# A change to a kernel

A Trainium2 kernel in raw Bass. Each change is traced through the code before it is run; then its result is given, and at the end why.

## The inputs

From the reference program:

~~~python
D_MODEL = 1024
BATCH = 1
SEQ = 2048
DEPTH = 1
GRID_W = 64
CTX_LEN = 256
N_HEADS = 8
N_KV_HEADS = 2
HEAD_DIM = 64
WINDOW = 128
BLOCK = 128
ROPE_BASE = 10000.0
M_HEADS = 4
M_DIM = 128
CHUNK = 128
CONV_W = 3
ATT_WIDTH = N_HEADS * HEAD_DIM
KV_WIDTH = N_KV_HEADS * HEAD_DIM
M_WIDTH = M_HEADS * M_DIM
MIX_WIDTH = ATT_WIDTH + M_WIDTH
IN_SPLITS = (ATT_WIDTH, KV_WIDTH, KV_WIDTH, M_WIDTH, M_WIDTH, M_WIDTH, M_WIDTH, 4 * M_HEADS)
IN_COLS = sum(IN_SPLITS)
N_EXPERTS = 16
EXPERT_FF = 512
CAPACITY = 2
EPS = 1e-6
NEG = -1e30
f32 = jnp.float32
D_MIX = D_MODEL
ATTN_HEADS = 4
QK_NOPE_DIM = 128
QK_ROPE_DIM = 64
QK_HEAD_DIM = QK_NOPE_DIM + QK_ROPE_DIM
V_HEAD_DIM = 128
ATTN_WIDTH = ATTN_HEADS * V_HEAD_DIM
Q_LORA_RANK = 256
KV_LORA_RANK = 128
ROPE_THETA = 10000.0
Q_BLOCK = 128
LRU_WIDTH = D_MIX - ATTN_WIDTH
LRU_HEADS = 4
LRU_BLOCK = LRU_WIDTH // LRU_HEADS
CONV_WIDTH = 4
LRU_C = 8.0
IN_PROJ_WIDTH = Q_LORA_RANK + KV_LORA_RANK + QK_ROPE_DIM + 2 * LRU_WIDTH
def setup_inputs(seed=0):
    out = dict(first_inputs(seed))
    for name, value in second_inputs(seed + 1).items():
        if name != "x":
            out[name + "_2"] = value
    return out
def setup_inputs(seed=0):
    import zlib
    import numpy as np
    out = dict(_drawn_inputs(seed))
    spreads = {}
    factors = {'norm1_w': 5.118,
     'norm2_w': 6.051,
     'q_norm_w': 8.0,
     'k_norm_w': 8.0,
     'sink': 8.0,
     'mlstm_norm_w': 5.51,
     'norm1_g_2': 3.895,
     'q_a_norm_2': 8.0,
     'kv_a_norm_2': 11.626,
     'q_norm_2': 8.0,
     'k_norm_2': 8.0,
     'lru_ba_2': 64.0,
     'lru_bx_2': 48.728,
     'attn_out_norm_2': 31.2,
     'lru_out_norm_2': 28.024,
     'b_router_group_2': 38.792,
     'b_router_expert_2': 45.272,
     'conv_b_2': 8.0,
     'norm2_g_2': 8.0}
    for name, (base, spread) in spreads.items():
        noise = np.random.default_rng([zlib.crc32(name.encode()), seed]).standard_normal(out[name].shape)
        drawn = base * np.exp(spread * noise) if base else spread * noise
        out[name] = __import__('jax').numpy.asarray(drawn.astype(out[name].dtype))
    for name, factor in factors.items():
        out[name] = (out[name] * factor).astype(out[name].dtype)
    return out
~~~

## The kernel

This version passes the check below. Parts that the changes do not touch are left out, as marked.

~~~python
from contextlib import ExitStack
import concourse.bass as bass
import numpy as np
from concourse import mybir
F32 = mybir.dt.float32
BF16 = mybir.dt.bfloat16
I32 = mybir.dt.int32
U32 = mybir.dt.uint32
ALU = mybir.AluOpType
ACT = mybir.ActivationFunctionType
AX = mybir.AxisListType.X
P = 128
D = 1024
KD = D // P
# ... lines 15 to 19 left out
BANK = 512
# ... lines 21 to 39 left out
    def __init__(self, engine, sem, turn=0, per=0, first=0):
        self.engine, self.sem, self.base, self.n = engine, sem, turn * per + first, 0
# ... lines 42 to 55 left out
    def sb(self, name, shape, dt=F32):
        return self.stack.enter_context(self.nc.sbuf_tensor(f"{self.name}_{name}", shape, dt))
    def ps(self, name, shape, dt=F32):
        return self.stack.enter_context(self.nc.psum_tensor(f"{self.name}_{name}", shape, dt))
    def sem(self, name):
        self.sems.append(self.nc.alloc_semaphore(f"{self.name}_{name}"))
        return self.sems[-1]
# ... lines 63 to 99 left out
        self.WIDE = Modulation.ACROSS * BANK
# ... lines 101 to 104 left out
    def load(self, sp, n):
        if n >= self.RING:
            sp.wait_ge(self.made, n - self.RING + 1)
        g, k = divmod(n, KD)
        sp.dma_start(self.w[:, n % self.RING, :], self.w_ada[k * P:(k + 1) * P, g * self.WIDE:(g + 1) * self.WIDE]
                     ).then_inc(self.landed[n % self.RING], 16)
    def join(self, s, results, K, vector, b_ada, norms, rows_out, banks):
        self.K, self.vector, self.b_ada, self.norms, self.rows_out, self.banks = K, vector, b_ada, norms, rows_out, banks
        self.cols, *self.scales = results
        self.c = s.sb("mod_c", [P, KD, Modulation.QUAD])
        self.b = s.sb("mod_b", [P, Modulation.TURNS, BANK])
        self.row = s.sb("mod_row", [P, Modulation.TURNS, BANK])
        self.norm_w = s.sb("mod_norm_w", [P, 2, KD])
        names = ("cleared", "small_in", "silued", "made", "added", "turned", "copied", "scaled", "stored")
        (self.cleared, self.small_in, self.silued, self.made, self.added, self.turned, self.copied, self.scaled,
         self.stored) = (s.sem("mod_" + n) for n in names)
        self.SMALL = 16 * (1 + Modulation.ACROSS + 2)
# ... lines 122 to 146 left out
    def add(self, dve, g):
        if g == 0:
            dve.wait_ge(self.small_in, self.SMALL)
        dve.wait_ge(self.made, (g + 1) * KD)
        dve.tensor_tensor(self.row[:, g, :], self.banks[g], self.b[:, g, :], ALU.add).then_inc(self.added, 1)
# ... lines 152 to 180 left out
        self.view, self.x_rows = w_in.rearrange("(k p) n -> p k n", p=P), x_rows
        self.x_landed = [nc.alloc_semaphore(f"inp1_x_landed{j}") for j in range(2)]
        self.fm_landed, self.tm_landed = nc.alloc_semaphore("inp1_fm_landed"), nc.alloc_semaphore("inp1_tm_landed")
    def load(self, sp):
        for j in range(2):
            sp.dma_start(self.x[:, j, :], self.x_rows[j * P:(j + 1) * P, :]).then_inc(self.x_landed[j], 16)
        self.load_columns(sp, self.fm_landed, 768, 768 + FM_COLS)
        self.load_columns(sp, self.tm_landed, 0, 768)
# ... lines 189 to 193 left out
def first_modulation(nc, K, results, c, vectors, w_mod, b_mod, norm1, first_weights):
# ... lines 195 to 197 left out
    with Stage(nc, "mod1") as s:
# ... lines 199 to 203 left out
        psT = s.ps("psT", [P, BANK])
        landed = [s.sem(f"landed{k}") for k in range(0, KD, 2)]
        names = ("cleared", "small_in", "silued", "made", "added", "turned", "copied", "scaled")
        cleared, small_in, silued, made, added, turned, copied, scaled = (s.sem(n) for n in names)
# ... lines 208 to 244 left out
        def _(dve):
# ... lines 246 to 253 left out
            for v in range(NV):
                dve.scalar_tensor_tensor(out=scale1[:, :, v], in0=cols[:, 8:16, v], scalar=1.0, in1=norm_w[:, :],
                                         op0=ALU.add, op1=ALU.mult).then_inc(scaled, 1)
            dve.wait_ge(scaled, NV)
class EarlyColumns:
    def __init__(self, nc, stack, name, w_in, n_fm):
# ... lines 260 to 270 stand in the diff
        self.cols, self.scale2, self.c = results[0], results[2], c
# ... lines 272 to 288 left out
    def load(self, sp, g, r, passed):
        if r or not isinstance(g, int) or g > 1:
            sp.wait_ge(self.made, g * 2 - 2 + r)
            sp.sem_inc(passed, 1)
        sp.dma_start(self.w[:, :], self.w_mod[bass.ds(g * P - P, P), (1 + r) * self.A * BANK:(2 + r) * self.A * BANK]
                     ).then_inc(self.landed, 16)
# ... lines 295 to 305 left out
    def add(self, dve, g, r, bank):
        if isinstance(g, int) and g == 1:
            dve.wait_ge(self.small_in, self.SMALL)
        else:
            dve.wait_ge(self.added, g * 2 - 3 + r)
        dve.wait_ge(self.made, g * 2 - 1 + r)
        dve.tensor_tensor(self.row[:, r, :], self.row[:, r, :], bank, ALU.add).then_inc(self.added, 1)
# ... lines 313 to 334 left out
def first_projection(nc, K, groups, first_weights, late_mod, rope, q_norm, k_norm, taps, tm_out, qT_out, kT_out, conv_out, tm_k,
                     gate_rows):
    TB, G, D2 = 2, 256, M_DIM
    w, x, x_landed = first_weights.w, first_weights.x, first_weights.x_landed
    n_cols, fm_lo, tm_chunks = w.shape[2], 768, TM1
    H, W, KEEP = HEADS + KV_HEADS, ATT_W + KV_W, ATT_W + 128
    NF, NC = FM_COLS // P, len(tm_chunks)
    NT = TB * NC
    U, NB = NF + NT, 3
    total = sum(g[1] for g in groups)
    MOD_AFTER = (NF + 4, NF + 8)
    CTX_CONV = {NF + 1: [(total - 2, 3)], NF + 2: [(total - 2, 4), (total - 2, 5)], NF + 4: [(total - 2, 6), (total - 2, 7)],
# ... lines 347 to 358 stand in the diff
    tm_at_ctx = {1: tm_at[1], 2: tm_at[2], 4: TM1_W - 16}
    def is_ctx(g):
        return isinstance(g, int) and g == total - 1
# ... lines 362 to 365 left out
    def fast(g):
        return not first_turn(g) and not is_ctx(g)
# ... lines 368 to 375 left out
    with Stage(nc, "inp1") as s:
# ... lines 377 to 379 left out
        tm = s.sb("tm", [P, TB, TM1_W])
        wt = s.sb("wt", [P, W])
        cs = s.sb("cs", [P, 2, TB, 64])
        qsq = s.sb("qsq", [P, TB, W])
        qst = s.sb("qst", [P, TB, 3, H])
        t = s.sb("t", [P, 4, W // 2])
# ... lines 386 to 391 stand in the diff
        tap = s.sb("tap", [P, 3, NF])
        y = s.sb("y", [P, NF, G])
        kt = s.sb("kt", [P, TB, 4, P])
        psT = s.ps("psT", [P, 4, BANK])
        psU = s.ps("psU", [P, NB, BANK])
        psX = s.ps("psX", [P, BANK])
        y_ctx, kt_ctx = (x[:, j, :].rearrange("p (a b) -> p a b", a=4) for j in range(2))
        mod = LateModulation(nc, s, *late_mod)
        fixed = s.sem("fixed")
        FIXED = 16 * (H + 1)
        cs_landed = [s.sem(f"cs_landed{j}") for j in range(2)]
# ... lines 403 to 431 stand in the diff
            return not isinstance(g, int) or g >= by
        def turns(engine, body):
            at = 0
            for m, (xs, n, A, B) in enumerate(groups):
                after = None
                if m + 1 < len(groups):
                    after = (at + n, (at + n) % 2, 0, *groups[m + 1][:1], *groups[m + 1][2:])
# ... lines 439 to 449 left out
        first = (0, 0, 0, groups[0][0], *groups[0][2:])
        @block.sync
        def _(sp):
            def load(g, par, i, xs, A, B):
                for j in range(TB):
                    if late(g):
                        sp.wait_ge(turned, g * TB * 2 - TB * 2 + 2 * (j + 1))
                    sp.dma_start(x[:, j, :], xs[bass.ds(i * G + j * P, P), :]).then_inc(x_landed[j], 16)
# ... lines 458 to 479 left out
        def _(dve):
# ... lines 481 to 527 left out
            def rotate_keys(b, par):
# ... lines 529 to 544 left out
                F = HEAD // 2
                lo, hi = kv[:, :, :, 0:F], kv[:, :, :, F:HEAD]
# ... lines 547 to 567 left out
            def convolve(b, par, f):
                ch = Chain(dve, cch, b, 2 * NF, 2 * f - (2 * Q_UNITS if is_ctx(b) else 0))
                yf = y_ctx[:, f - Q_UNITS, :] if is_ctx(b) else y[:, f, :]
                if f == 0 and late(b):
                    dve.wait_ge(y_stored, b * 16)
                    dve.wait_ge(k_turned, b * TB)
                ch.done(dve.tensor_scalar(yf, fm[:, par, f, 0:G], tap[:, 0, f:f + 1], None, ALU.mult))
                for q in (1, 2):
                    ins = dve.scalar_tensor_tensor(out=yf, in0=fm[:, par, f, q:q + G], scalar=tap[:, q, f:f + 1],
                                                   in1=yf, op0=ALU.mult, op1=ALU.add)
# ... lines 578 to 583 stand in the diff
                    dve.wait_ge(hT_ready, g * TB * 2 + TB * 2)
                    ins = dve.tensor_tensor(left[:, 0, :, :], rows_of(par, 0, 1), rows_of(par, 1, 1), ALU.add)
                elif n == 2:
                    dve.wait_ge(left_made, at_g + 1)
                    ins = dve.tensor_tensor(left[:, 1, :, :], left[:, 0, :, :], rows_of(par, 0, 0), ALU.subtract)
                elif n == 4:
                    dve.wait_ge(left_made, at_g + 2)
                    ins = dve.tensor_tensor(left[:, 1, :, :], rows_of(par, 1, 0), left[:, 1, :, :], ALU.subtract)
# ... lines 592 to 616 stand in the diff
                dve.tensor_copy(gate_rows[:, bass.ds(backward, 1), 8:16], tm[:, j, TM1_W - 8:TM1_W].unsqueeze(1)).then_inc(gated, 1)
            def fast_body(g, par, following):
                b, other = g - 1, 1 - par
                if following:
                    norm(*following)
# ... lines 622 to 661 stand in the diff
                if fast(g):
                    fast_body(g, par, following)
                    return
                if following:
# ... lines 666 to 671 stand in the diff
                        edges(g, par, True)
                        for f in range(3):
                            convolve(g - 1, 1 - par, f)
                for j in range(TB):
                    if late(g):
                        dve.wait_ge(tm_stored[j], g * 16)
                    for c, lo, n, at, by in chunks_of(g):
# ... lines 679 to 686 left out
                        elif late(g) and j * NC + c < NF:
                            convolve(g - 1, 1 - par, j * NC + c)
                        if not is_ctx(g) and u in MOD_AFTER:
                            mod.add(dve, g + 1, MOD_AFTER.index(u), psT[:, MOD_AFTER.index(u), :])
# ... lines 691 to 697 stand in the diff
            dve.wait_ge(w_ready, 1)
            dve.wait_ge(zeroed, 2)
            turns(dve, body)
            mod.finish(dve)
            dve.wait_ge(gated, 2 * TB * total)
        @block.scalar
        def _(act):
# ... lines 705 to 752 left out
            def body(g, par, following):
# ... lines 754 to 758 left out
                for u in range(made_from, NF):
# ... lines 760 to 766 left out
                    if u in K_AT(g) and late(g, 2):
                        k_keep(g - 2, K_AT(g).index(u))
                if following:
# ... lines 770 to 777 stand in the diff
                        q_root_ctx(g)
                    gate_conv(g - 1)
            root(*first)
            evacuate(*first)
            act.wait_ge(zeroed, 2)
# ... lines 783 to 794 left out
        def _(pe):
# ... lines 796 to 820 left out
            def turn_k(b, j, q_done):
# ... lines 822 to 824 left out
                else:
                    pe.wait_ge(q_kept, q_done * 3)
                    if not isinstance(b, int) or b > 0:
                        pe.wait_ge(k_kept, b * TB)
                for h in range(4):
                    mm = pe.transpose(psX[:, h * P:(h + 1) * P], y[:, 4 + h, j * P:(j + 1) * P], K["ident"][:, :])
                mm.then_inc(k_turned, 1)
# ... lines 832 to 838 stand in the diff
                        turn(*following)
                    if u < NB:
                        pe.wait_ge(tm_kept, g * NT)
                    elif u - NB < NF:
                        pe.wait_ge(fm_kept, g * NF + u - NB + 1)
                    else:
                        wait_taken(pe, g, STEPS[u - NB - NF])
                    step = STEPS[u - NF] if u >= NF else None
                    if step is None:
# ... lines 848 to 868 stand in the diff
                        turn_k(g - 2, (2, 4).index(u), g - 1)
                    if u in (NF + 1, NF + 3, NF + 5):
                        turn_q(g - 1, (u - NF - 1) // 2)
            def body(g, par, following):
# ... lines 873 to 886 left out
                if not late(g):
                    pe.wait_ge(first_weights.fm_landed, 16 * 2)
                for u in range(made_from, U):
                    if u == NF and following:
                        turn(*following)
                    if u == NF and not late(g):
                        pe.wait_ge(first_weights.tm_landed, 16 * 4)
                    if u not in made:
                        continue
                    same_bank = [v for v in made if v < u and v % NB == u % NB]
                    if same_bank:
                        if same_bank[-1] < NF:
                            pe.wait_ge(fm_kept, g * NF + same_bank[-1] + 1)
                        else:
                            pe.wait_ge(tm_kept, g * NT + same_bank[-1] - NF + 1)
                    elif late(g):
                        pe.wait_ge(tm_kept, g * NT)
                    for k in range(KD):
# ... lines 905 to 907 left out
                        else:
                            j, lo, n = columns[u]
# ... lines 910 to 941 left out
        def _(pool):
# ... lines 943 to 948 left out
            def put_q(b):
# ... lines 950 to 954 left out
                pool.sem_inc(passed, 1)
                pool.dma_start(kT_out[:, bass.ds(place(b), G)], okT[:, :, :].rearrange("p j t -> p (j t)")).then_inc(q_stored, 16)
            def put_y(b):
                pool.wait_ge(scaled, b + 1)
# ... lines 959 to 965 stand in the diff
                if not is_ctx(g):
                    mod.choose_c(pool, g + 1, par)
                if is_ctx(g):
# ... lines 969 to 989 left out
class OutWeights:
    def __init__(self, nc, stack, name, w_out, halves, first_place):
        self.nc, self.stack, self.name, self.view = nc, stack, name, w_out.rearrange("(k p) n -> p k n", p=P)
        self.half, self.ahead = [first_place], halves
# ... lines 994 to 996 left out
    def add(self, stack):
        self.half.append(stack.enter_context(self.nc.sbuf_tensor(f"{self.name}{len(self.half)}", [P, KD // 2, D], F32)))
    def load(self, sp, h):
        lo = h * KD // 2
        for k in range(0, KD // 2, 2):
            sp.dma_start(self.half[h][:, k:k + 2, :], self.view[:, lo + k:lo + k + 2, :]).then_inc(self.landed[h], 16)
# ... lines 1003 to 1008 left out
class OutRows:
    def __init__(self, nc, stack, name, layer, n_logits, rows_in, h_back, mo_rows, turned_in, x_in, norm_w, w_router, gate_row,
                 x_rows=None, gate_landed=None):
        def tile(part, shape):
            return stack.enter_context(nc.sbuf_tensor(f"{name}_{part}", shape, F32))
# ... lines 1014 to 1025 left out
        self.mix_landed, self.direct_landed, self.x_landed = (
            [nc.alloc_semaphore(f"{name}_{part}_landed{j}") for j in range(2)] for part in ("mix", "direct", "x"))
# ... lines 1028 to 1064 left out
    def weights_of(self, a, n):
        return self.weights[:, :].rearrange("p (a n) -> p a n", a=a)
# ... lines 1067 to 1081 left out
    def load(self, sp, c):
        for tile, rows in ((self.kk, self.k_rows), (self.v, self.v_rows)):
            sp.dma_start(tile[:, bass.ds(c, 1), :, 0:M_DIM].rearrange("p c h d -> p (c h) d"),
                         rows[bass.ds(c * P, P), :].rearrange("p (h d) -> p h d", h=M_HEADS)).then_inc(self.landed, 16)
# ... lines 1086 to 1361 left out
    NC, H = ROWS // P, M_HEADS
    W = NC * H
    def __init__(self, nc, s, K, g, b_gates, banks, steps):
        NC, H, W = self.NC, self.H, self.W
# ... lines 1366 to 1395 left out
    def load(self, sp):
        sp.dma_start(self.bg[:, :], self.b_gates.to_broadcast([P, 16])).then_inc(self.landed, 16)
# ... lines 1398 to 1481 left out
        K, g, NC, H, W, flat = self.K, self.g, self.NC, self.H, self.W, self.flat
# ... lines 1483 to 1541 left out
    NC = ROWS // P
# ... lines 1543 to 1797 left out
        self.landed, self.made, self.dch, self.exp_in, self.exped, self.chosen = (
            s.sem(f"{name}_{part}") for part in ("landed", "made", "dch", "exp_in", "exped", "chosen"))
        self.count = 0
    def load(self, sp):
        G, E = GROUPS2, EXPERTS2
        sp.dma_start(self.bias[:, 0:G], self.picks.b_group.to_broadcast([P, G])).then_inc(self.landed, 16)
        sp.dma_start(self.bias[:, G:G + E], self.picks.b_expert.to_broadcast([P, E])).then_inc(self.landed, 16)
# ... lines 1805 to 1837 left out
        ch.done(dve.scalar_tensor_tensor(out=e[:, :, :], in0=out_g[:, :, :], scalar=-NEG, in1=self.lg[:, :, G:G + E],
                                         op0=ALU.mult, op1=ALU.add))
# ... lines 1840 to 1852 left out
        ch.done(dve.scalar_tensor_tensor(out=e[:, :, :], in0=oh[:, :, :], scalar=-4.0, in1=e[:, :, :], op0=ALU.mult, op1=ALU.add))
# ... lines 1854 to 1861 left out
        to = (self.gp, self.e)[n]
# ... lines 1863 to 1865 left out
    NT = SEQ // P
    PAIRS = NT // 2
    NG = M_HEADS if layer == 1 else 1
    GW = 512 // NG
    KH = KD // 2
    given = rows is not None
    P1, P2, P6, P5, P3, P7, P4 = range(7)
    NPR = 7
    def made_by(q, i=P4):
        return 2 + NPR * (q - 1) + i + 1 if q else 2
# ... lines 1876 to 1892 left out
        right = ring.lent() if ring else s.sb("right", [P, 3, KH * BANK])
# ... lines 1894 to 2061 left out
            def join(q, i, to, other, done, n):
                dve.wait_ge(made, made_by(q, i))
                dve.wait_ge(parted, n)
                dve.tensor_tensor(to, bank(q, i), other, ALU.add).then_inc(done, 1)
# ... lines 2066 to 2355 left out
    ROUNDS, LAST = 15, 30
# ... lines 2357 to 2369 left out
        base = s.sb("base", [P, 3])
# ... lines 2371 to 2397 left out
        psT = s.ps("psT", [P, BANK])
# ... lines 2399 to 2637 left out
def experts(nc, name, K, units, J, FF, x_rows, table, wg, wu, wd, scale2, shift2, n_gates, gate_row, target, next_columns, shared):
    FB = FF // P
    N = J * P
    KH, FH = KD // 2, FB // 2
    assert FB == 4 and J == 2
    P1, P2, P6, P5, P3, P7, P4 = range(7)
    NPR, PLAIN = 14, 8
    LAST = units - 1
# ... lines 2646 to 2652 stand in the diff
        return base(e) + (7 if down else 0) + i + 1
    def joined_by(e, i, down=False):
        return base(e) + (7 if down else 0) + {P2: 1, P6: 2, P5: 3, P3: 4, P7: 6, P4: 7}[i]
# ... lines 2656 to 2662 left out
    with Stage(nc, name) as s:
# ... lines 2664 to 2678 left out
        def borrow(a, n):
            lo = taken_of_lent[0]
# ... lines 2681 to 2689 left out
        psT = s.ps("psT", [P, 2, BANK])
# ... lines 2691 to 2722 left out
        def _(sp):
            for e in range(units):
# ... lines 2725 to 2736 left out
                    sp.wait_ge(made, base(e - 1))
# ... lines 2738 to 2745 stand in the diff
                p = e % 2
# ... lines 2747 to 2784 left out
        def _(pe):
# ... lines 2786 to 2818 left out
            def plain_down(e):
                pe.wait_ge(joined, base(e) + FB)
                pe.wait_ge(down_landed[e % 2], 16 * (e // 2 + 1))
                for r in range(J):
                    for h in range(2):
                        n = base(e) + FB + 2 * r + h
                        room(n)
                        for f in range(FB):
                            mm = pe.matmul(bank(n), hT[:, f, r * P:(r + 1) * P], d_w[:, e % 2, f, h * BANK:(h + 1) * BANK],
                                           start=(f == 0), stop=(f == FB - 1))
                        mm.then_inc(made, 1)
# ... lines 2830 to 2863 left out
            def down(e):
# ... lines 2865 to 2876 left out
                down_product(e, P7, h_of(0, 0), d_of(e, 0, 1))
                pe.wait_ge(d_right, 4 * (e - 1) + 4)
                down_product(e, P4, h_of(1, 0), d_of(e, 1, 0))
            for q in range(4):
# ... lines 2881 to 2891 stand in the diff
                if e > LAST:
# ... lines 2893 to 2899 left out
            def silu_plain(e):
                for f in range(FB):
                    act.wait_ge(made, base(e) + f + 1)
                    if f >= 2:
                        act.wait_ge(joined, base(e) + f - 1)
                    act.activation(sg[:, f % 2 * N:(f % 2 + 1) * N], bank(base(e) + f)[:, 0:N], ACT.Silu).then_inc(silued, 1)
                    for q in ((), (0,), (1,), (2, 3))[f]:
                        evacuate(e + 1, q)
            def silu(e, n):
                act.wait_ge(joined, joined_by(e, P3 if n else P2))
                act.activation(gates[n], gates[n], ACT.Silu).then_inc(silued, 1)
            def keep(e, down, to):
                act.wait_ge(made, made_by(e, P1, down))
                act.activation(to, bank(made_by(e, P1, down) - 1), ACT.Copy).then_inc(kept, 1)
# ... lines 2914 to 2920 stand in the diff
                silu(e, 0)
                for q in range(3):
                    evacuate(e + 1, q)
                silu(e, 1)
# ... lines 2925 to 2931 stand in the diff
                dve.wait_ge(gathered[e % 2], STORES * (e // 2 + 1))
                dve.tensor_copy(gc[:, e % 2, :], xg[e % 2][:, :, e + D:e + D + 1].rearrange("p r g -> p (r g)")).then_inc(gc_ready, 1)
            def mix_plain(e):
                for f in range(FB):
                    dve.wait_ge(silued, silued_before(e) + f + 1)
                    dve.tensor_tensor(hT[:, f, :], sg[:, f % 2 * N:(f % 2 + 1) * N], bank(base(e) + f)[:, N:2 * N], ALU.mult
                                      ).then_inc(joined, 1)
            def weigh_plain(e):
                dve.wait_ge(gc_ready, e + 1)
                if e == 0:
                    dve.wait_ge(fixed, 16)
                all_stored(dve, e - 2)
                for r in range(J):
                    for h in range(2):
                        n = base(e) + FB + 2 * r + h
                        dve.wait_ge(made, n + 1)
# ... lines 2948 to 2954 stand in the diff
                    if e > 1:
                        dve.wait_ge(made, made_by(e - 1, P5))
                    ins = dve.tensor_tensor(ws1, up_of(e, 0), up_of(e, 1), ALU.add)
                elif n == 2:
# ... lines 2959 to 2962 left out
                elif n == 4:
                    dve.wait_ge(w_left, 4 * (e - 1) + 2)
                    if e > 1:
                        dve.wait_ge(made, made_by(e - 1, P3))
                    ins = dve.tensor_tensor(ws4, gate_of(e, 1), ws2, ALU.subtract)
                else:
                    dve.wait_ge(w_left, 4 * (e - 1) + 3)
# ... lines 2970 to 2976 stand in the diff
                    if e > 1:
                        dve.wait_ge(made, made_by(e - 1, P5))
                    ins = dve.tensor_tensor(xt1, x_of(e, 0, 1), x_of(e, 0, 0), ALU.subtract)
                elif n == 2:
# ... lines 2981 to 3019 left out
            def join(e, i, down, to, other, n):
                dve.wait_ge(made, made_by(e, i, down))
                if n:
                    dve.wait_ge(joined, base(e) + 7 * down + n)
                else:
                    dve.wait_ge(kept, 2 * (e - 1) + down + 1)
                dve.tensor_tensor(to, bank(made_by(e, i, down) - 1), other, ALU.add).then_inc(joined, 1)
# ... lines 3027 to 3040 left out
            weigh_plain(0)
# ... lines 3042 to 3048 stand in the diff
                join(e, P2, False, gates[0], U, 0)
                make_x_right(e, 4)
                make_d_right(e, 3)
                join(e, P6, False, U, U, 1)
# ... lines 3053 to 3072 left out
                join(e, P7, True, y_of(e, 0, 1), y_of(e, 0, 1), 4)
                join(e, P7, True, y_of(e, 0, 0), y_of(e, 0, 0), 5)
                join(e, P4, True, y_of(e, 0, 0), y_of(e, 0, 0), 6)
# ... lines 3076 to 3084 stand in the diff
QR, KVR = 256, 128
L_W = 512
def second_projection(nc, K, x_in, scale1, shift1, columns_in, positions, pos_row, inv, q_a_norm, kv_a_norm, w_q_b, w_kv_b, q_norm, k_norm,
                      conv_w, conv_b, w_a, b_a, w_x, b_x, lam, lru_norm, T_out, v_out, lru_out, first_head, shared, last_columns):
    TB, G, TURNS = 2, 256, SEQ // 256
    H, LB, TAPS = A_HEADS, L_W // P, 4
    NF = FM_COLS // P
    NP = NF // 2
    U = NP + TB
    L = G + TAPS - 1
    T, F = SEQ // P, ROPE // 2
# ... lines 3096 to 3106 left out
    with Stage(nc, "inp2") as s:
# ... lines 3108 to 3113 left out
        tm = s.sb("tm", [P, TB, TM2_W])
# ... lines 3115 to 3146 left out
        sp_ = s.sb("sp", [P, 6, LB])
        wg = s.sb("wg", [P, 2, LB, P])
        xc, r, ig, a, gel = (s.sb(n, [P, LB, G]) for n in ("xc", "r", "ig", "a", "gel"))
        lo = last_columns.lo
# ... lines 3151 to 3153 left out
        psT = s.ps("psT", [P, 2, BANK])
        psU = s.ps("psU", [P, 2, BANK])
# ... lines 3156 to 3171 left out
        gated, gated_squared = s.sem("gated"), s.sem("gated_squared")
# ... lines 3173 to 3186 left out
            def load(g):
                for j in range(TB):
                    if late(g):
                        sp.wait_ge(turned, g * (2 * TB) - 2 * TB + 2 * (j + 1))
                    sp.dma_start(x[:, j, :], x_in[bass.ds(g * G + j * P, P), :]).then_inc(x_landed[j], 16)
# ... lines 3192 to 3750 left out
        self.lo = stack.enter_context(nc.sbuf_tensor("lru_lo", [P, LB, G], F32))
# ... lines 3752 to 3764 left out
        self.T_in, self.v_in, self.first = T_in, v_in, first
        self.landed, self.v_landed = nc.alloc_semaphore("head0_landed"), nc.alloc_semaphore("head0_v_landed")
        self.rest_landed = nc.alloc_semaphore("head0_rest_landed")
    def load(self, sp):
        self.load_columns(sp, slice(0, self.first), self.landed, self.v_landed)
# ... lines 3770 to 3774 left out
        for half in range(2):
# ... lines 3776 to 3781 left out
    NT = SEQ // P
    H = A_HEADS
    NB = 5
# ... lines 3785 to 4165 left out
    def load(self, sp, e, j):
        sp.dma_start(self.wu[:, j, :, :, :].rearrange("p f k n -> p (f k n)"), self.w_up[bass.ds(e, 1), :, :].rearrange("e p n -> p (e n)")
                     ).then_inc(self.landed[j], 16)
        sp.dma_start(self.wd[:, j, :, :].rearrange("p f n -> p (f n)"), self.w_down[bass.ds(e, 1), :, :].rearrange("e p n -> p (e n)")
                     ).then_inc(self.landed[j], 16)
# ... lines 4171 to 4188 left out
        psU = s.ps("psU", [P, FB, BANK])
        psT = s.ps("psT", [P, 2, BANK])
# ... lines 4191 to 4514 left out
    I = {n: np.asarray(v) for n, v in inputs.items()}
# ... lines 4516 to 4555 left out
~~~

## The check

Each version is built for the chip and then run in the instruction-level simulator with its race detector on. The run must end, and the outputs must be finite and agree with the reference within bounds. A version can fail by a data race, a semaphore race, a deadlock, NaN or inf, wrong values, a read of memory that it has not written, or a refusal by the build. The simulator fills memory that was never written with NaN and refuses most reads of bytes that still belong to an earlier tile.

## Change 1, to the kernel above

~~~diff
--- before.py
+++ after.py
@@ -260,11 +260,10 @@
         self.w = stack.enter_context(nc.sbuf_tensor(name, [P, KD, w_in.shape[1]], F32))
         self.view, self.first = w_in.rearrange("(k p) n -> p k n", p=P), w_in.shape[1] - n_fm
         self.fm_landed, self.tm_landed = nc.alloc_semaphore(f"{name}_fm_landed"), nc.alloc_semaphore(f"{name}_tm_landed")
-    def load(self, sp):
-        for k in range(0, KD, 4):
-            sp.dma_start(self.w[:, k:k + 4, self.first:], self.view[:, k:k + 4, self.first:]).then_inc(self.fm_landed, 16)
-        for k in range(0, KD, 4):
-            sp.dma_start(self.w[:, k:k + 4, 0:self.first], self.view[:, k:k + 4, 0:self.first]).then_inc(self.tm_landed, 16)
+    def load_half(self, sp, n):
+        k = 4 * n
+        sp.dma_start(self.w[:, k:k + 4, self.first:], self.view[:, k:k + 4, self.first:]).then_inc(self.fm_landed, 16)
+        sp.dma_start(self.w[:, k:k + 4, 0:self.first], self.view[:, k:k + 4, 0:self.first]).then_inc(self.tm_landed, 16)
 class LateModulation:
     PARTS = 2
     def __init__(self, nc, s, results, c, w_mod, b_mod, norm2, rows_out):
@@ -347,12 +346,16 @@
                 NF + NC + 1: [], NF + NC + 2: [(total - 1, f) for f in range(M_W // P, NF)], NF + NC + 4: []}
     L = G + 2
     KH = KD // 2
-    P1, P2, P6, P5, P3, P7, P4 = "P1", "P2", "P6", "P5", "P3", "P7", "P4"
-    STEPS = [P1, P2, P6, (0, 1), (0, 3), P5, (0, 4), (1, 1), P3, P7, (1, 3), (1, 4), P4]
+    PRODUCTS = P1, P2, P6, P5, P3, P7, P4 = "P1", "P2", "P6", "P5", "P3", "P7", "P4"
+    PAIRS = ((2, 0), (1, 4))
+    WIDE, SLIM = range(2)
+    STEPS = [(P1, WIDE), (P2, WIDE), (P1, SLIM), (P2, SLIM), (P6, WIDE), (P6, SLIM), (0, 3), (P5, WIDE), (P5, SLIM), (1, 3),
+             (P3, WIDE), (P3, SLIM), (P7, WIDE), (P7, SLIM), (P4, WIDE), (P4, SLIM)]
     UW = NF + len(STEPS)
+    MOD_FAST = (NF + 4, NF + 12)
     step_at = {step: NF + n for n, step in enumerate(STEPS)}
-    kept_order = [P2, (0, 1), (0, 3), (0, 4), (1, 1), P3, P7, (1, 3), (1, 4), P4]
-    joined_order = [P6, P5, P7]
+    kept_order = [(P2, WIDE), (P2, SLIM), (0, 3), (1, 3), (P3, WIDE), (P3, SLIM), (P7, WIDE), (P7, SLIM), (P4, WIDE), (P4, SLIM)]
+    joined_order = [(P6, WIDE), (P6, SLIM), (P5, WIDE), (P5, SLIM), (P7, WIDE), (P7, SLIM)]
     Q_UNITS = M_W // P
     CTX_CHUNKS = {1: tm_chunks[1], 2: tm_chunks[2], 4: (n_cols - 16, 16)}
     tm_at = [sum(n for _, n in tm_chunks[:c]) for c in range(NC)]
@@ -386,6 +389,7 @@
         sq = t[:, :, :].rearrange("p a n -> p (a n)")[:, 0:D]
         right = s.sb("right", [P, KH, BANK])
         left = s.sb("left", [P, 2, KH, P])
+        gates_quadrant = s.sb("gates_quadrant", [P, KH, 16])
         o = s.sb("o", [P, TB, W])
         oT = s.sb("oT", [P, TB, 4, P])
         okT = s.sb("okT", [P, TB, P])
@@ -403,29 +407,35 @@
         tm_stored = [s.sem(f"tm_stored{j}") for j in range(TB)]
         names = ("dch", "rooted", "x_scaled", "turned", "hT_ready", "unit", "fm_kept", "tm_kept",
                  "w_ready", "squared", "summed", "q_rooted", "qch", "rotated", "q_turned", "q_kept", "q_stored",
-                 "first_kept", "joined", "t3_made", "right_made", "left_made", "zeroed", "edged", "cch", "conved", "silued", "scaled", "y_stored", "k_turned", "k_kept", "k_stored", "gated", "passed")
+                 "first_kept", "joined", "t3_made", "quadrant_saved", "right_made", "left_made", "zeroed", "edged", "cch", "conved", "silued", "scaled", "y_stored", "k_turned", "k_kept", "k_stored", "gated", "passed")
         (dch, rooted, x_scaled, turned, hT_ready, unit, fm_kept, tm_kept,
          w_ready, squared, summed, q_rooted, qch, rotated, q_turned, q_kept, q_stored,
-         first_kept, joined, t3_made, right_made, left_made, zeroed, edged, cch, conved, silued, scaled, y_stored, k_turned, k_kept, k_stored, gated, passed) = (s.sem(n) for n in names)
+         first_kept, joined, t3_made, quadrant_saved, right_made, left_made, zeroed, edged, cch, conved, silued, scaled, y_stored, k_turned, k_kept, k_stored, gated, passed) = (s.sem(n) for n in names)
         block = s.block()
         qv = qT_out.rearrange("(g p) t -> p g t", p=P)
         cv = conv_out.rearrange("(f p) t -> p f t", p=P)
         kv = tm_k.rearrange("(t p) c -> p t c", p=P)
-        b11, t3, b21, b22 = (w[:, depth * KH:(depth + 1) * KH, lo:lo + BANK]
-                             for depth, lo in ((0, tm_chunks[2][0]), (0, tm_chunks[0][0]), (1, tm_chunks[2][0]), (1, tm_chunks[0][0])))
+        rights = right[:, :, :], qsq[:, :, :].rearrange("p j n -> p (j n)")[:, 0:KH * 256].rearrange("p (k n) -> p k n", k=KH)
+        def weights_of(pair, depth, half):
+            lo, n = tm_chunks[PAIRS[pair][half]]
+            return w[:, depth * KH:(depth + 1) * KH, lo:lo + n]
+        b11, t3, b21, b22 = ([weights_of(pair, depth, half) for pair in range(2)] for depth, half in ((0, 0), (0, 1), (1, 0), (1, 1)))
+        t3_gates = t3[SLIM][:, :, 240:256]
         def rows_of(par, depth, j):
             return hT[:, par, depth * KH:(depth + 1) * KH, j * P:(j + 1) * P]
-        def joint(j, c):
-            return tm[:, j, tm_at[c]:tm_at[c] + BANK]
+        def joint(pair, j, half):
+            c = PAIRS[pair][half]
+            return tm[:, j, tm_at[c]:tm_at[c] + tm_chunks[c][1]]
         def step_bank(step):
-            return psU[:, step_at[step] % NB, :]
+            n = 272 if step[1] == 3 and step[0] in (0, 1) else tm_chunks[PAIRS[step[1]][0]][1]
+            return psU[:, step_at[step] % NB, 0:n]
         def wait_made(engine, g, step):
             engine.wait_ge(unit, units_before(g) + step_at[step] + 1)
         def wait_taken(engine, g, step):
-            if step == P1:
-                engine.wait_ge(first_kept, g)
-            elif step in joined_order:
-                engine.wait_ge(joined, g * 3 - 3 + joined_order.index(step) + 1)
+            if step[0] == P1:
+                engine.wait_ge(first_kept, g * 2 - 1 + step[1])
+            elif step in joined_order and step not in kept_order or step[0] == P7:
+                engine.wait_ge(joined, g * 6 - 6 + joined_order.index(step) + 1)
             else:
                 engine.wait_ge(tm_kept, g * NT + kept_order.index(step) + 1)
         def late(g, by=1):
@@ -578,6 +588,7 @@
                     if q == 1:
                         ch.done(ins)
                 ins.then_inc(conved, 1)
+            right_order = [(WIDE, 2), (SLIM, 2), (WIDE, 1), (SLIM, 1), (WIDE, 3), (WIDE, 4), (SLIM, 3), (SLIM, 4)]
             def make_left(g, par, n):
                 at_g = g * 4 - 4
                 if n == 1:
@@ -592,25 +603,27 @@
                 else:
                     ins = dve.tensor_tensor(left[:, 0, :, :], rows_of(par, 0, 0), rows_of(par, 0, 1), ALU.subtract)
                 ins.then_inc(left_made, 1)
-            def make_right(g, n):
-                at_g = g * 4 - 4
-                if n == 2:
-                    dve.wait_ge(t3_made, 1)
-                    ins = dve.tensor_tensor(right[:, :, :], t3, b11, ALU.add)
+            def make_right(g, pair, n):
+                at_g = g * 8 - 8 + right_order.index((pair, n))
+                to = rights[pair]
+                if n in (2, 3):
+                    dve.wait_ge(t3_made, pair + 1)
+                    ins = dve.tensor_tensor(to, t3[pair], b11[pair], ALU.add)
                 else:
-                    dve.wait_ge(right_made, at_g + (1 if n == 1 else 3))
-                    ins = dve.tensor_tensor(right[:, :, :], b22 if n == 1 else b21, right[:, :, :], ALU.subtract)
+                    dve.wait_ge(right_made, g * 8 - 8 + right_order.index((pair, n - 1 if n == 4 else 2)) + 1)
+                    ins = dve.tensor_tensor(to, b22[pair] if n == 1 else b21[pair], to, ALU.subtract)
                 ins.then_inc(right_made, 1)
-            def join(g, step, to, other, after, done):
+            def join(g, step, j, half, other, done, after):
+                pair = step[1]
                 wait_made(dve, g, step)
-                if after:
-                    wait_taken(dve, g, after)
-                dve.tensor_tensor(to, step_bank(step), other, ALU.add).then_inc(done, 1)
+                if after == P1:
+                    dve.wait_ge(first_kept, g * 2 - 1 + pair)
+                else:
+                    dve.wait_ge(joined, g * 6 - 6 + joined_order.index((after, pair)) + 1)
+                dve.tensor_tensor(joint(pair, j, half), step_bank(step), joint(pair, 1, other), ALU.add).then_inc(done, 1)
             def keep_step(g, step):
-                j, c = step
-                lo, n = tm_chunks[c]
                 wait_made(dve, g, step)
-                dve.tensor_copy(tm[:, j, tm_at[c]:tm_at[c] + n], step_bank(step)[:, 0:n]).then_inc(tm_kept, 1)
+                dve.tensor_copy(tm[:, step[0], tm_at[3]:tm_at[3] + 272], step_bank(step)).then_inc(tm_kept, 1)
             def keep_gates(g, j):
                 dve.tensor_copy(gate_rows[:, bass.ds(tile_of(g) + j, 1), 0:8], tm[:, j, TM1_W - 16:TM1_W - 8].unsqueeze(1)).then_inc(gated, 1)
                 backward = CTX // P - 1 - j if is_ctx(g) else g * (-TB) + (ROWS // P - 1 - j)
@@ -622,40 +635,48 @@
                 rotate(b, other)
                 make_left(g, par, 1)
                 make_left(g, par, 2)
-                make_right(g, 2)
+                make_right(g, WIDE, 2)
+                make_right(g, SLIM, 2)
                 dve.wait_ge(fm_kept, g * NF + NF)
                 edges(b, other, False)
-                dve.wait_ge(tm_stored[0], g * 16)
-                join(g, P2, joint(0, 2), joint(1, 2), P1, tm_kept)
+                for j in range(TB):
+                    dve.wait_ge(tm_stored[j], g * 16)
+                join(g, (P2, WIDE), 0, 0, 0, tm_kept, P1)
                 convolve(b, other, 0)
-                join(g, P6, joint(1, 2), joint(1, 2), P1, joined)
-                make_right(g, 1)
+                join(g, (P2, SLIM), 0, 0, 0, tm_kept, P1)
+                join(g, (P6, WIDE), 1, 0, 0, joined, P1)
+                make_right(g, WIDE, 1)
+                join(g, (P6, SLIM), 1, 0, 0, joined, P1)
+                make_right(g, SLIM, 1)
                 make_left(g, par, 4)
-                keep_step(g, (0, 1))
-                convolve(b, other, 1)
                 keep_step(g, (0, 3))
                 mod.add(dve, g + 1, 0, psT[:, 0, :])
+                join(g, (P5, WIDE), 1, 1, 0, joined, P6)
+                convolve(b, other, 1)
+                join(g, (P5, SLIM), 1, 1, 0, joined, P6)
+                make_left(g, par, 3)
+                make_right(g, WIDE, 3)
+                keep_step(g, (1, 3))
+                make_right(g, WIDE, 4)
+                join(g, (P3, WIDE), 0, 1, 1, tm_kept, P5)
+                make_right(g, SLIM, 3)
+                make_right(g, SLIM, 4)
+                join(g, (P3, SLIM), 0, 1, 1, tm_kept, P5)
+                dve.wait_ge(tm_kept, g * NT + kept_order.index((P3, SLIM)) + 1)
+                keep_gates(g, 0)
                 convolve(b, other, 2)
-                dve.wait_ge(tm_stored[1], g * 16)
-                join(g, P5, joint(1, 0), joint(1, 2), P6, joined)
-                make_left(g, par, 3)
-                keep_step(g, (0, 4))
-                make_right(g, 2)
-                keep_step(g, (1, 1))
+                join(g, (P7, WIDE), 1, 1, 1, tm_kept, P5)
+                join(g, (P7, WIDE), 1, 0, 0, joined, P6)
                 convolve(b, other, 3)
-                make_right(g, 4)
-                join(g, P3, joint(0, 0), joint(1, 0), P5, tm_kept)
-                keep_gates(g, 0)
+                join(g, (P7, SLIM), 1, 1, 1, tm_kept, P5)
+                join(g, (P7, SLIM), 1, 0, 0, joined, P6)
+                mod.add(dve, g + 1, 1, psT[:, 1, :])
                 convolve(b, other, 4)
-                mod.add(dve, g + 1, 1, psT[:, 1, :])
-                join(g, P7, joint(1, 0), joint(1, 0), P5, tm_kept)
-                join(g, P7, joint(1, 2), joint(1, 2), P6, joined)
                 convolve(b, other, 5)
-                keep_step(g, (1, 3))
+                join(g, (P4, WIDE), 1, 0, 0, tm_kept, P7)
                 convolve(b, other, 6)
-                keep_step(g, (1, 4))
+                join(g, (P4, SLIM), 1, 0, 0, tm_kept, P7)
                 convolve(b, other, 7)
-                join(g, P4, joint(1, 2), joint(1, 2), P7, tm_kept)
                 dve.wait_ge(tm_kept, g * NT + NT)
                 keep_gates(g, 1)
             def body(g, par, following):
@@ -666,6 +687,7 @@
                     norm(*following)
                 if late(g):
                     rotate(g - 1, 1 - par)
+                    dve.tensor_copy(t3_gates, gates_quadrant[:, :, :]).then_inc(quadrant_saved, 1)
                     dve.wait_ge(fm_kept, g * NF + NF)
                     edges(g - 1, 1 - par, is_ctx(g))
                     if is_ctx(g):
@@ -691,7 +713,10 @@
                     dve.wait_ge(tm_kept, g * NT + (j + 1) * NC)
                     keep_gates(g, j)
                 if first_turn(g):
-                    dve.tensor_tensor(t3, b22, t3, ALU.subtract).then_inc(t3_made, 1)
+                    dve.tensor_tensor(t3[WIDE], b22[WIDE], t3[WIDE], ALU.subtract).then_inc(t3_made, 1)
+                    dve.tensor_copy(gates_quadrant[:, :, :], t3_gates).then_inc(quadrant_saved, 1)
+                    dve.wait_ge(quadrant_saved, 1)
+                    dve.tensor_tensor(t3[SLIM], b22[SLIM], t3[SLIM], ALU.subtract).then_inc(t3_made, 1)
             norm(*first)
             dve.wait_ge(fixed, FIXED)
             dve.tensor_scalar(wt[:, 0:ATT_W], wt[:, 0:ATT_W], -HEAD ** -0.5, None, ALU.mult).then_inc(w_ready, 1)
@@ -770,8 +795,9 @@
                     evacuate(*following)
                 if fast(g):
                     act.wait_ge(tm_stored[1], g * 16)
-                    wait_made(act, g, P1)
-                    act.activation(joint(1, 2), step_bank(P1), ACT.Copy).then_inc(first_kept, 1)
+                    for pair in (WIDE, SLIM):
+                        wait_made(act, g, (P1, pair))
+                        act.activation(joint(pair, 1, 0), step_bank((P1, pair)), ACT.Copy).then_inc(first_kept, 1)
                 if late(g):
                     q_keep(g - 1)
                     if is_ctx(g):
@@ -832,7 +858,8 @@
             def fast_body(g, par, following):
                 lhs = {P1: rows_of(par, 0, 0), P2: rows_of(par, 1, 0), P6: left[:, 1, :, :], P5: left[:, 0, :, :],
                        P3: left[:, 1, :, :], P7: left[:, 0, :, :], P4: rows_of(par, 1, 1)}
-                rhs = {P1: b11, P2: b21, P6: right[:, :, :], P5: right[:, :, :], P3: b22, P7: t3, P4: right[:, :, :]}
+                rhs = {P1: b11, P2: b21, P6: rights, P5: rights, P3: b22, P7: t3, P4: rights}
+                right_of = {P6: 1, P5: 3, P4: 6}
                 pe.wait_ge(hT_ready, g * TB * 2 + TB * 2)
                 for u in range(UW):
                     if u == NF and following:
@@ -848,21 +875,22 @@
                         for k in range(KD):
                             mm = pe.matmul(psU[:, u % NB, 0:G], w[:, k, fm_lo + u * P:fm_lo + (u + 1) * P],
                                            hT[:, par, k, :], start=(k == 0), stop=(k == KD - 1))
-                    elif step in lhs:
-                        if step in (P6, P3, P7):
-                            pe.wait_ge(left_made, g * 4 - 4 + {P6: 2, P3: 3, P7: 4}[step])
-                        if step in (P6, P5, P4):
-                            pe.wait_ge(right_made, g * 4 - 4 + {P6: 1, P5: 2, P4: 4}[step])
+                    elif step[0] in lhs:
+                        i, pair = step
+                        if i in (P6, P3, P7):
+                            pe.wait_ge(left_made, g * 4 - 4 + {P6: 2, P3: 3, P7: 4}[i])
+                        if i in right_of:
+                            pe.wait_ge(right_made, g * 8 - 8 + right_of[i] + pair * (2 if i == P4 else 1))
                         for k in range(KH):
-                            mm = pe.matmul(psU[:, u % NB, :], lhs[step][:, k, :], rhs[step][:, k, :], start=(k == 0), stop=(k == KH - 1))
+                            mm = pe.matmul(step_bank(step), lhs[i][:, k, :], rhs[i][pair][:, k, :], start=(k == 0), stop=(k == KH - 1))
                     else:
-                        j, (lo, n) = step[0], tm_chunks[step[1]]
+                        j, (lo, n) = step[0], tm_chunks[3]
                         for k in range(KD):
                             mm = pe.matmul(psU[:, u % NB, 0:n], hT[:, par, k, j * P:(j + 1) * P], w[:, k, lo:lo + n],
                                            start=(k == 0), stop=(k == KD - 1))
                     mm.then_inc(unit, 1)
-                    if u + 1 in MOD_AFTER:
-                        r = MOD_AFTER.index(u + 1)
+                    if u + 1 in MOD_FAST:
+                        r = MOD_FAST.index(u + 1)
                         pe.wait_ge(hT_ready, g * TB * 2 + TB * 4)
                         mod.product(pe, g + 1, r, par, psT[:, r, :])
                     if u in (2, 4) and late(g, 2):
@@ -959,7 +987,7 @@
                 pool.sem_inc(passed, 1)
                 pool.dma_start(cv[:, :, bass.ds(place(b), G)], y[:, :, :]).then_inc(y_stored, 16)
             def put_tm(g, j):
-                pool.wait_ge(tm_kept, g * NT + (kept_order.index(P3) + 1 if fast(g) and j == 0 else (j + 1) * NC))
+                pool.wait_ge(tm_kept, g * NT + (kept_order.index((P3, SLIM)) + 1 if fast(g) and j == 0 else (j + 1) * NC))
                 hi = tm_at[3] if is_ctx(g) else TM1_W
                 pool.dma_start(tm_out[bass.ds(place(g) + j * P, P), W:hi], tm[:, j, W:hi]).then_inc(tm_stored[j], 16)
             def body(g, par, following):
@@ -2646,7 +2674,7 @@
     STORES = 16 * J
     BANKS = 6
     def plain(e):
-        return e in (0, LAST)
+        return e == 0
     def base(e):
         return PLAIN + NPR * (e - 1) if e else 0
     def made_by(e, i, down=False):
@@ -2738,8 +2766,10 @@
                 sp.dma_start(d_w[:, j, :, :], wd[e:e + 1, :, :].rearrange("e (k p) n -> p (e k) n", p=P)).then_inc(down_landed[j], 16)
                 if e == 0:
                     sp.dma_start(gr[:, :], gate_row.to_broadcast([P, D])).then_inc(fixed, 16)
-            sp.wait_ge(made, base(LAST))
-            next_columns.load(sp)
+            sp.wait_ge(made, made_by(LAST, P4))
+            next_columns.load_half(sp, 0)
+            sp.wait_ge(made, made_by(LAST, P4, True))
+            next_columns.load_half(sp, 1)
         @block.gpsimd
         def _(pool):
             def gather(e):
@@ -2881,11 +2911,9 @@
                 turn(0, q)
             plain_up(0)
             plain_down(0)
-            for e in range(1, LAST):
+            for e in range(1, units):
                 up(e)
                 down(e)
-            plain_up(LAST)
-            plain_down(LAST)
         @block.scalar
         def _(act):
             def evacuate(e, q):
@@ -2914,7 +2942,7 @@
             for q in range(4):
                 evacuate(0, q)
             silu_plain(0)
-            for e in range(1, LAST):
+            for e in range(1, units):
                 if e > 1:
                     act.wait_ge(mixed, 2 * (e - 1))
                 keep(e, False, U)
@@ -2925,7 +2953,6 @@
                 evacuate(e + 1, 3)
                 all_stored(act, e - 2)
                 keep(e, True, y_of(e, 0, 0))
-            silu_plain(LAST)
         @block.vector
         def _(dve):
             def keep_gates(e):
@@ -2948,7 +2975,7 @@
                         dve.scalar_tensor_tensor(out=y_of(e, r, h), in0=bank(n), scalar=gc[:, e % 2, r:r + 1],
                                                  in1=gr[:, h * BANK:(h + 1) * BANK], op0=ALU.mult, op1=ALU.mult).then_inc(joined, 1)
             def make_w_left(e, n):
-                if e == LAST:
+                if e > LAST:
                     return
                 if n == 1:
                     dve.wait_ge(up_landed[e % 2], 32 * (e // 2 + 1))
@@ -2970,7 +2997,7 @@
                     ins = dve.tensor_tensor(up_of(e, 0), gate_of(e, 0), up_of(e, 0), ALU.subtract)
                 ins.then_inc(w_left, 1)
             def make_x_right(e, n):
-                if e == LAST:
+                if e > LAST:
                     return
                 if n == 1:
                     dve.wait_ge(xT_ready, 4 * e + 4)
@@ -3042,7 +3069,7 @@
             make_w_left(1, 4)
             make_w_left(1, 3)
             make_x_right(1, 3)
-            for e in range(1, LAST):
+            for e in range(1, units):
                 keep_gates(e)
                 make_d_right(e, 1)
                 make_d_right(e, 2)
@@ -3076,9 +3103,6 @@
                 weigh(e, 0)
                 make_w_left(e + 1, 3)
                 make_x_right(e + 1, 3)
-            keep_gates(LAST)
-            mix_plain(LAST)
-            weigh_plain(LAST)
 ROPE, NOPE, VD = 64, 128, 128
 QK = ROPE + NOPE
 A_HEADS = 4
~~~

### Trace

1. Hunks in order.
- `EarlyColumns.load` becomes `load_half(n)`: same four DMAs, regrouped by depth half, on `fm_landed` and `tm_landed`.
- `STEPS` grows from 13 to 16: one Strassen set over chunks (2,0), WIDE, and one over (1,4), SLIM. `kept_order` and `joined_order` are redefined, and `MOD_FAST` is added.
- New tile `gates_quadrant` [P,4,16]; `rights[SLIM]` aliases `qsq`; new semaphore `quadrant_saved`; new views `b11`, `t3`, `b21`, `b22`.
- `step_bank`, `wait_taken`, `make_right`, `join`, `keep_step` and the DVE `fast_body` are rewritten.
- The context turn restores `t3_gates`; the first turn saves it and forms two `t3`.
- ACT keeps P1 twice into `tm[:,1]`. PE's `fast_body` and `put_tm`'s threshold follow.
- `experts`: only expert 0 stays plain; the last one goes through `up`/`down`. The column loads get two new waits.

2. Shapes. The input splits give 2832 columns, 1024 of them in fm, so NF=8 and TM1_W=1808. Old code copied chunk 3 as a plain step, and `step_bank` now fixes 272; `t3_gates` at 240:256 fixes chunk 4 at 256. Chunks 512, 256, 512, 272, 256 sum to 1808, so NC=5 and NT=10. `kept_order` has 10 entries, which agrees with NT. `rights[SLIM]` needs 4*256=1024 of 1280 floats in `qsq`. All fit.

3. Algebra. P1 is kept in `joint(pair,1,0)`. P2 gives (0,half 0)=P2+P1. P6 updates (1,0). P5 gives (1,1)=P5+(1,0). P3 gives (0,1)=P3+(1,1). P7 is added to (1,1) and to (1,0). P4 is added to (1,0). This is the old sequence per pair, with `t3=b22-t3`, n=2 giving t3+b11, n=1 b22 minus that, and n=4 b21 minus that. The signs match the old code.

4. Counts at g=1. DVE increments `tm_kept` as P2W, P2S, (0,3), (1,3), P3W, P3S, P7W, P7S, P4W, P4S, exactly `kept_order`. `joined` goes P6W, P6S, P5W, P5S, P7W, P7S: 1 to 6, base g*6-6=0. `first_kept` is waited at 1 and 2, and ACT issues WIDE then SLIM. At g=2 these are 3 and 4, and the `joined` base is 6. `put_tm` for j=0 waits for 6, by which P2W, P2S, (0,3), P3W and P3S have filled row 0. Correct.

5. `right_made`: DVE issues W2,S2,W1,S1,W3,W4,S3,S4, identical to `right_order`. PE waits 1 and 2 for P6, 3 and 4 for P5, 6 and 8 for P4. Does an overwrite meet a matmul still reading? W1 follows the P6W join, which waits for that unit; S1 follows P6S; W3 follows P5W; S3 follows P5S; next turn's W2 follows the P4 joins. `left[1]` is rewritten after P6S and `left[0]` after P5S, so both pairs have been consumed. Closed.

6. PSUM ring, NB=3. Units 8 to 23. Unit 11 waits for P1W, 12 for P2W, 13 for P1S, 14 for P2S, 15 for P6W, 18 for P5W, 21 for P3W, 23 for P7W. For P7, `wait_taken` uses `joined`, the second of the two joins reading the bank, so nothing is overwritten early. Units 0 to 2 of the next turn wait `tm_kept` g*NT. No bank is reused early.

7. Deadlock? PE needs ACT's P1 keep before unit 11; ACT first runs `evacuate(*following)`, served by `turn` at u=8. ACT's second keep needs unit 10, with only `turn_q(g-1,0)` in front of it on PE, after unit 9. `q_keep` comes later on ACT, and a `turn_q` after unit 11 can wait for it safely. DVE's `mod.add` 0 needs the product placed after unit 11, its neighbour `keep_step((0,3))` unit 14; `mod.add` 1 needs the one after unit 19 and comes after P7S, unit 21. Progress holds.

8. Can ACT's new write of chunk 1 in `tm[:,1]` meet `rotate(g-1)` on DVE, which uses the key columns 512:640? `tm_stored[1]` covers only columns W onward. PE reaches unit 10 after `turn_q(g-1,0)`, which transposes rotated rows. How much of `rotate` the `rotated` count covers there is in lines left out. The printed lines show an ordering path, not its full extent; this stays a residual risk.

9. `qsq` alias: `make_right(SLIM,2)` follows `rotate` on DVE, and the next `rotate` follows P4S's join. The writer of the squares is left out.

10. Context gates. The first turn copies `t3_gates` to `gates_quadrant`, waits `quadrant_saved` 1, then subtracts. The context turn writes it back. Does PE read chunk 4 too soon, as nothing waits for 2? Context unit NF+4=12 shares bank 0 with unit 9, so PE waits `tm_kept` g*NT+2, raised by a DVE copy of chunk 1 issued after the restoring copy; the Trainium skill calls the VectorE queue strict FIFO. Chunks 1 and 2 hold b11 and b21 columns, never altered. PE's last P7S read precedes its join. Ordered.

11. `keep_gates(g,0)` waits for P3S and reads chunk 4 of row 0; `keep_gates(g,1)` waits for all NT. Good.

12. Experts. With `base(e)=8+14*(e-1)`, up and down of LAST make 14 more counts; both new SP thresholds, `made_by(LAST,P4)` and `made_by(LAST,P4,True)`, are reached. Calls with e+1 beyond the end: `make_w_left` and `make_x_right` now return for e>LAST; `evacuate(units,q)` was already called from `silu_plain(LAST)`, and its neighbourhood shows `if e > LAST`. Without that guard change, LAST's left and right operands would be missing; with it they are formed.

13. Column loads: totals stay 32 per semaphore, as two fm and two tm DMAs. Does half 0 overwrite borrowed scratch still in use? It starts when the last up product is complete, so matmul operands for up are dead, but DVE still joins `U` and `gates` then. Which tiles `borrow` places in depth 0 to 3 is left out. Half 1 waits for every down product, the same kind of point as the old gate.

14. Every new operand is SBUF or a PSUM bank read by DVE or ACT, with at most one PSUM input each; matmul widths are at most 512. `gates_quadrant` adds 256 bytes per partition.

15. Forecast: no printed line yields a fault; counts, ring and algebra agree at each trip. The riskiest new accesses are ACT's chunk 1 write against `rotate`, closed as far as printed by the `turn_q` placed before unit 10, and the half 0 load, gated by `made_by(LAST,P4)`. Should either fail, a data race would come first. A pass is the likelier result.

Verdict before the run: it passes the check (chance of passing: 69 in 100).

### Result

The version failed with a data race.

~~~text
RaceCondition: Single-core race (core 0)
WRITE(inp1_tm) without proper synchronization with prior op READ(inp1_tm) which is DVE instruction #71, but this WRITE is only synchronized with DVE instructions through #64.
Prior Instruction I-511 : DVE TensorTensor out=[dt.float32@inp1_t_set+960:[[1280, 128], [1, 320]]] in=[dt.float32@inp1_tm_set+1808:[[3616, 128], [64, 10], [1, 32]], dt.float32@inp1_cs_set+96:[[256, 128], [0, 10], [1, 32]]] op=AluOpType.mult  update:S[inp1_qch]++1
Current Instruction I-2052 : ACT Activation wait:S[inp1_unit]>=29 out=[dt.float32@inp1_tm_set+2320:[[3616, 128], [1, 256]]] in=[dt.float32@inp1_psU_set+512:[[1536, 128], [1, 256]], 0, 1, 0] func=ActivationFunctionType.Copy  update:S[inp1_first_kept]++1
~~~

## Trying a fix

Step 8's residual risk is the fault: I-2052 is the `(P1, SLIM)` keep (`inp1_unit` 29 = 18+10+1) at 1808+512; DVE #71 is a row 1 rotation read, ordered only through #64. ACT needs a DVE count raised after `rotate`: `left_made` at `g * 4 - 3`, before that keep.

~~~diff
--- before.py
+++ after.py
@@ -798,4 +798,6 @@
                     for pair in (WIDE, SLIM):
                         wait_made(act, g, (P1, pair))
+                        if pair == SLIM:
+                            act.wait_ge(left_made, g * 4 - 3)
                         act.activation(joint(pair, 1, 0), step_bank((P1, pair)), ACT.Copy).then_inc(first_kept, 1)
                 if late(g):
~~~

`make_left(g, par, 1)` raises `left_made` to `g * 4 - 3` after all of `rotate`, so the keep then follows every rotation read. Later increments come from DVE in order. A deadlock would need DVE, before that `make_left` increment, to wait directly or through another engine for ACT work behind this keep; the printed order shows none, but the bodies of `norm` and `rotate` are left out. The `qsq` alias and the half 0 column load into borrowed scratch remain the larger risks that the first race may hide. Chance of passing: 73 in 100.

The patched version passed the check.

The run confirms the order and ends without deadlock; the patched version was not run on a chip. The patch cures the race. It also puts the `SLIM` keep behind `make_left(g, par, 1)`, slightly more than `rotate` alone, and gives up that keep's overlap with the rotation; the `WIDE` keep stays free. That nothing in `rotate` waits for this keep was assumed from left-out lines. The two larger risks in the forecast brought no failure.

## Why change 1 failed

The Trainium skill's architecture page says that engines run in parallel unless a semaphore orders them, so a chip could rotate overwritten keys too (not run). The ACT block's printed waits before the keep do not supply that order for row 1: `tm_stored[1]` concerns a store of `W:hi`, and the `(P1, SLIM)` product on PE follows only `turn_q(g - 1, 0)`, which does not cover the rotation of row 1. In the passing kernel ACT kept P1 in chunk 2, from column 768, and `keep_step(g, (1, 1))` wrote chunk 1 on DVE itself, after `rotate`.

The trace in hindsight. Step 8 went wrong. It asked exactly the right question, "Can ACT's new write of chunk 1 in `tm[:,1]` meet `rotate(g-1)` on DVE", found the overlap at 512:640, then left it as "a residual risk"; step 15 called it closed "as far as printed by the `turn_q`".

Step 8 had itself said that the path's full extent is not shown; step 15 then let one `turn_q` call stand for the whole rotation. The printed lines argue against that: `turn_q(g - 1, (u - NF - 1) // 2)` runs after units 9, 11 and 13, so only index 0 precedes unit 10, while the rotation reaches row 1 as well. An overlap between two engines with no covering wait should have set the verdict.

The counts in step 4, the `right_made` order in step 5 and the bank ring in step 6 agree with the printed code, and the patched version passed with them unchanged.

To carry over. When a change moves a write to another engine or into other columns of a shared tile, list the instructions that still read the old contents of exactly those columns and require, for each engine other than the writer's that has such readers, a wait before the write, direct or through a chain of waits, that covers its last read; a wait that covers only the first part of the reader's work does not close the question.
